# A change to a kernel

A Trainium2 kernel in Tile. Each change is traced through the code before it is run; then its result is given, and at the end why.

## The inputs

From the reference program:

~~~python
D_MODEL = 1024
BATCH = 1
SEQ = 256
DEPTH = 2
PLE_DIM = 256
DIFF_HEADS = 8
DIFF_HEAD_DIM = 64
DIFF_V_DIM = 2 * DIFF_HEAD_DIM
MLA_HEADS = 8
MLA_Q_RANK = 384
MLA_KV_RANK = 256
MLA_NOPE_DIM = 64
MLA_ROPE_DIM = 32
MLA_V_DIM = 64
ROPE_THETA = 10000.0
REL_BUCKETS = 32
REL_MAX_DIST = 128
DENSE_FF = 2816
N_EXPERTS = 8
TOP_K = 2
EXPERT_FF = 3584
EXPERT_BLOCK = 128
Q_BLOCK = 128
EPS = 1e-5
DEEPNORM_ALPHA = (2.0 * DEPTH) ** 0.25
DEEPNORM_BETA = (8.0 * DEPTH) ** -0.25
N_DENSE = (DEPTH + 1) // 2
N_MOE = DEPTH // 2
DIFF_Q_COLS = DIFF_HEADS * 2 * DIFF_HEAD_DIM
DIFF_K_COLS = DIFF_HEADS * 2 * DIFF_HEAD_DIM
DIFF_V_COLS = DIFF_HEADS * DIFF_V_DIM
GATE_COLS = 2 * D_MODEL
IN_SIZES = (DIFF_Q_COLS, DIFF_K_COLS, DIFF_V_COLS, MLA_Q_RANK, MLA_KV_RANK, MLA_ROPE_DIM, GATE_COLS)
IN_SPLIT_IDX = [sum(IN_SIZES[:j + 1]) for j in range(len(IN_SIZES) - 1)]
IN_COLS = sum(IN_SIZES)
kernel_name = "hybrid_diffattn_mla_gated_moe_deepnorm"
~~~

The reference program's inputs, by name, type and shape:

~~~text
x: float32 [1, 256, 1024]
p: float32 [2, 1, 256, 256]
positions: int32 [1, 256]
rel_bias_table: float32 [32, 8]
w_in: float32 [2, 1024, 5792]
b_gate: float32 [2, 2048]
lambda_q1: float32 [2, 64]
lambda_k1: float32 [2, 64]
lambda_q2: float32 [2, 64]
lambda_k2: float32 [2, 64]
diff_subln_g: float32 [2, 128]
mla_q_norm_g: float32 [2, 384]
w_uq: float32 [2, 384, 768]
mla_kv_norm_g: float32 [2, 256]
w_ukv: float32 [2, 256, 1024]
w_branch_diff: float32 [2, 1024, 1024]
w_branch_mla: float32 [2, 512, 1024]
w_out: float32 [2, 1024, 1024]
ln_mix_g: float32 [2, 1024]
ln_mix_b: float32 [2, 1024]
dense_w1: float32 [1, 1024, 2816]
dense_w3: float32 [1, 1024, 2816]
dense_w2: float32 [1, 2816, 1024]
router_w: float32 [1, 1024, 8]
expert_w1: float32 [1, 8, 1024, 3584]
expert_w3: float32 [1, 8, 1024, 3584]
expert_w2: float32 [1, 8, 3584, 1024]
w_ple_gate: float32 [2, 1024, 1024]
w_ple_proj: float32 [2, 256, 1024]
ln_ffn_g: float32 [2, 1024]
ln_ffn_b: float32 [2, 1024]
~~~

## The kernel

This version passes the check below. Parts that the changes do not touch are left out, as marked.

~~~python
import contextlib
import math
import numpy as np
import concourse.bass as bass
import concourse.tile as tile
from concourse import mybir
from concourse.masks import make_identity
F32 = mybir.dt.float32
F32R = mybir.dt.float32r
BF16 = mybir.dt.bfloat16
I32 = mybir.dt.int32
U32 = mybir.dt.uint32
AF = mybir.ActivationFunctionType
OP = mybir.AluOpType
AX = mybir.AxisListType
PSUM = bass.MemoryType.PSUM
D = 1024
T = 256
DEPTH = 2
KC = D // 128
H = 8
FF = 2816
NE = 8
EF = 3584
EPS = 1e-5
ALPHA = (2.0 * DEPTH) ** 0.25
# ... lines 27 to 30 left out
C_DQ, C_DK, C_DV, C_CQ, C_G = 0, 1024, 2048, 3072, 3744
BLK = (slice(0, 128), slice(128, 384))
MM_BUFS = 4
RAW_BUFS = 4
XRAW_BUFS = 2
HI_BUFS, XHI_BUFS = 3, 2
LO_BUFS, XLO_BUFS = 2, 2
MH_BUFS = 5
LCAP, SCAP = 128, 64
# ... lines 40 to 43 left out
    for _ in range(n):
# ... lines 45 to 49 left out
def shape_consts():
# ... lines 51 to 57 left out
    lo = np.array([np.min(n[bucket == i]) for i in b], np.float64)
    hi = np.array([np.max(n[bucket == i]) for i in b], np.float64)
    lo[0], hi[31] = -big, big
    c = np.zeros((128, 18), np.float32)
    c[:, 0] = np.tile(lo, 4)
    c[:, 1] = np.tile(hi, 4)
    c[:, 2:18] = inv[None, :]
    return c
class Net:
    def __init__(self, tc, ins, consts, out, tap=None):
        self.tc, self.nc, self.i, self.c, self.out = tc, tc.nc, ins, consts, out
        self.rsum = {}
# ... lines 70 to 76 stand in the diff
            raw = self.xp.tile([128, 2048], F32, name="raw", tag="xraw", bufs=XRAW_BUFS)
        else:
            raw = self.wp.tile([128, 2048], F32, name="raw", tag="raw", bufs=RAW_BUFS)
        self.turn += 1
        self.nc.sync.dma_start(raw[:, :a * b].rearrange("p (a b) -> p a b", a=a), src)
        return raw
    def parts(self, raw, a, b):
        nc = self.nc
        hi = self.wp.tile([128, 2048], F32R, name="whi", tag="whi", bufs=HI_BUFS)
        lo = self.wp.tile([128, 2048], F32R, name="wlo", tag="wlo", bufs=LO_BUFS)
        step = max(1, self.width // b) * b
        for c0 in range(0, a * b, step):
            s = slice(c0, min(c0 + step, a * b))
            self.latest = nc.scalar.copy(hi[:, s], raw[:, s])
            with self.after(self.hold.pop() if self.hold else None):
                nc.vector.tensor_tensor(lo[:, s], raw[:, s], hi[:, s], op=OP.subtract)
        return [[t[:, k * b:(k + 1) * b] for k in range(a)] for t in (hi, lo)]
    def stream(self, src, a, b):
        return self.parts(self.fetch(src, a, b), a, b)
    @staticmethod
    def rows(w, k0, nk, c0, ncol):
        return w[k0 * 128:(k0 + nk) * 128, c0:c0 + ncol].rearrange("(k p) n -> p k n", p=128)
    def mm3(self, ps, sh, sl, mh, ml, first, last):
        mm = self.nc.tensor.matmul
        mm(ps, sh, ml, start=first, stop=False)
        mm(ps, sh, mh, start=False, stop=False)
        mm(ps, sl, mh, start=False, stop=last)
    def after(self, i):
        return self.tc.issue_after(i.ins) if i else contextlib.nullcontext()
    def split(self, hi, lo, src):
        self.nc.scalar.copy(hi, src)
        self.nc.vector.tensor_tensor(lo, src, hi, op=OP.subtract)
    def rsqrt(self, y, s, n, d):
        nc = self.nc
        a = self.sp.tile([128, 16], F32, name="na", tag="na", bufs=3)[:, :n]
        nc.vector.tensor_scalar(a, s, -0.5 / d, -0.5 * EPS, op0=OP.mult, op1=OP.add)
        nc.vector.tensor_scalar(y.bitcast(I32), a.bitcast(I32), -0.5, RSQRT_MAGIC, op0=OP.mult, op1=OP.add)
        t = self.sp.tile([128, 16], F32, name="nt", tag="nt", bufs=3)[:, :n]
        for _ in range(3):
            if n == 1:
                nc.vector.scalar_tensor_tensor(t, y, a, y, op0=OP.mult, op1=OP.mult)
            else:
                nc.vector.tensor_tensor(t, y, y, op=OP.mult)
                nc.vector.tensor_tensor(t, t, a, op=OP.mult)
            nc.vector.scalar_tensor_tensor(y, t, 1.5, y, op0=OP.add, op1=OP.mult)
# ... lines 122 to 125 left out
        self.ident = cp.tile([128, 128], F32, name="ident")
# ... lines 127 to 135 left out
        for r0, nr, nm in ((0, 6, "mla_q_norm_g"), (6, 4, "mla_kv_norm_g"), (10, 2, "diff_subln_g")):
# ... lines 137 to 145 left out
        for c0 in (0, 256):
# ... lines 147 to 152 left out
        for a, nm in enumerate(("lambda_q1", "lambda_q2", "lambda_k1", "lambda_k2")):
# ... lines 154 to 169 left out
    def rope_tables(self):
        nc, cp, i = self.nc, self.cp, self.i
        with self.tc.tile_pool(name="rope", reuse_waits="tile", bufs=1) as rp:
# ... lines 173 to 205 left out
            self.cs = cp.tile([128, 2, 2, 16], F32, name="cs")
# ... lines 207 to 214 left out
        self.bias = self.bp.tile([128, H, 384], F32, name="bias")
# ... lines 216 to 221 left out
        parts = self.bparts = []
# ... lines 223 to 230 left out
        ih_, fh_ = (bp.tile([128, 768], F32, name=nm, tag="ed", bufs=2) for nm in ("bpi", "bpf"))
# ... lines 232 to 248 left out
    def bias_unit(self, u):
        nc, bp, fl = self.nc, self.mp, self.bpos
        lo, hi = self.cst[:, 0:1], self.cst[:, 1:2]
        qb, ng, k0, g0 = (0, 32, 320, 8 * u) if u < 4 else (1, 64, 256, 8 * (u - 4))
# ... lines 253 to 257 left out
        nc.vector.tensor_scalar(mx, d, lo, hi, op0=OP.max, op1=OP.min)
        nc.vector.tensor_tensor(oh, d, mx, op=OP.is_equal)
        ps = self.ap.tile([128, 512], F32, name="bps", tag="at")
# ... lines 261 to 266 left out
        if u in (3, 11):
            for c0 in ((0,) if u == 3 else (256,)):
                nc.gpsimd.affine_select(out=self.bias[:, :, c0:c0 + 128], in_=self.bias[:, :, c0:c0 + 128],
                                        pattern=[[0, H], [-1, 128]], compare_op=OP.is_ge, fill=NEG, base=0,
                                        channel_multiplier=1)
    def transpose_x(self, tb, cs=(0, 1)):
        nc = self.nc
        for k0 in (4 * c for c in cs):
            ps = self.ap.tile([128, 4, 128], F32, name="xps", tag="at")
            for k in range(4):
                nc.tensor.transpose(ps[:, k, :], self.x[:, tb, (k0 + k) * 128:(k0 + k + 1) * 128], self.ident)
            self.split(self.xh[:, k0:k0 + 4, tb * 128:(tb + 1) * 128],
                       self.xl[:, k0:k0 + 4, tb * 128:(tb + 1) * 128], ps)
    def new_xt(self):
        self.x2 = self.tp.tile([128, KC, 2, T], F32R, name="x2", tag="x2")
# ... lines 282 to 333 stand in the diff
            kk = k0 + k
            self.mm3(ps, lhs[0][:, kk, s], lhs[1][:, kk, s], hv[k], lv[k], kk == 0, kk == ntot - 1)
    def ws(self, ps, hv, lv, a, nk, rhs):
        cs = slice(a * 128, (a + 1) * 128)
        for k in range(nk):
            self.mm3(ps, hv[k][:, cs], lv[k][:, cs], rhs[0][:, k, :], rhs[1][:, k, :], k == 0, k == nk - 1)
    def wide(self, ps, hv, lv, a, nk, x2):
        mm = self.nc.tensor.matmul
        cs = slice(a * 128, (a + 1) * 128)
        both = ps.rearrange("p a b -> p (a b)")
        for k in range(nk):
            end = k == nk - 1
            hi = (both, hv[k][:, cs], x2[:, k].rearrange("p a b -> p (a b)"))
            lo = (ps[:, 0], lv[k][:, cs], x2[:, k, 0])
            for m, one in enumerate((lo, hi) if end else (hi, lo)):
                mm(*one, start=k == 0 and m == 0, stop=end and m == 1)
    def mixer(self, l):
        nc, i = self.nc, self.i
        w_in = i["w_in"][l]
        mp, sp = self.mp, self.sp
        xt = (self.xh, self.xl)
        first = l == 0
# ... lines 356 to 358 left out
        for c0, n in ((C_CQ, 384), (C_CQ + 384, 288)):
            pss = [self.mmp.tile([128, 512], F32, name="cps", tag="mm")[:, :n] for _ in range(2)]
            for k0 in (0, 4):
                hv, lv = self.ready.pop() if self.ready else self.stream(self.rows(w_in, k0, 4, c0, n), 4, n)
# ... lines 363 to 367 left out
        for j, (c0, n) in enumerate(((0, 384), (384, 288))):
# ... lines 369 to 371 left out
        for tb in range(2):
# ... lines 373 to 377 left out
        for tb in range(2):
# ... lines 379 to 411 left out
        vm = mp.tile([128, 2, H, 64], F32, name="vm", tag="vm")
# ... lines 413 to 419 left out
        hv, lv = self.stream(self.rows(i["w_ukv"][l], 0, 2, 0, 1024), 2, 1024)
# ... lines 421 to 431 left out
        for tb in range(2):
# ... lines 433 to 460 left out
        st = self.mla_scores(0, qt, kt)
# ... lines 462 to 473 left out
        gt = mp.tile([128, 2, 2 * D], F32, name="gt", tag="gt")
# ... lines 475 to 479 left out
                self.bg = mp.tile([128, 512], F32, name="bg", bufs=2)
# ... lines 481 to 493 left out
        st = self.diff_scores(l, 0, dq, dk)
        for h in range(H):
            e, rc = st
            if h + 1 < H:
                st = self.diff_scores(l, h + 1, dq, dk)
            pt = self.probs_t(e[:, 0])
            gates((h + 4) % 8)
            self.diff_out(h, pt, rc, v, oa, oss)
            if h % 4 == 3:
# ... lines 503 to 505 left out
                self.rsqrt(rv, ov, 8, 128)
# ... lines 507 to 509 left out
                for a in (0, 2):
                    ps = self.ap.tile([128, 2, T], F32, name="otp", tag="at")
                    for hh in range(2):
                        for tb in range(2):
                            nc.tensor.transpose(ps[:, hh, tb * 128:(tb + 1) * 128], oa[:, tb, h0 + a + hh, :], self.ident)
                    hs = slice(h0 + a, h0 + a + 2)
                    nc.scalar.mul(oth[:, hs], ps, self.sg[:, l:l + 1])
                    nc.vector.scalar_tensor_tensor(otl[:, hs], ps, self.sg[:, l:l + 1], oth[:, hs], op0=OP.mult, op1=OP.subtract)
        self.tap(f"oa{l}", oa)
        for g in (2, 3, 0, 1):
# ... lines 520 to 525 stand in the diff
        def branch(c, g, nm, lhs, ks):
            pss = [self.mmp.tile([128, 512], F32, name=nm, tag="mm") for _ in range(2)]
            gs = slice(g * D + c * 512, g * D + (c + 1) * 512)
            for k0 in range(0, ks, 4):
                hv, lv = self.stream(self.rows(i[("w_branch_diff", "w_branch_mla")[g]][l], k0, 4, c * 512, 512), 4, 512)
                for tb in range(2):
                    self.xs(pss[tb], hv, lv, k0, 4, tb, ks, lhs)
            for tb in range(2):
                nc.vector.tensor_tensor(gt[:, tb, gs], gt[:, tb, gs], pss[tb], op=OP.mult)
        def merged(c):
            cs = slice(c * 512, (c + 1) * 512)
            for tb in range(2):
                m = gt[:, tb, cs]
                nc.vector.tensor_tensor(m, m, gt[:, tb, D + c * 512:D + (c + 1) * 512], op=OP.add)
                ps = self.mmp.tile([128, 4, 128], F32, name="mtp", tag="mm")
                for q in range(4):
                    nc.tensor.transpose(ps[:, q, :], m[:, q * 128:(q + 1) * 128], self.ident)
                ts = slice(tb * 128, (tb + 1) * 128)
                self.split(mh[:, 4 * c:4 * c + 4, ts], ml[:, 4 * c:4 * c + 4, ts], ps)
        def wout(k0, g):
            return self.stream(self.rows(i["w_out"][l], k0, 4, g * 512, 512), 4, 512)
        branch(0, 1, "bbp", (obh, obl), 4)
        branch(0, 0, "bap", (oth, otl), KC)
        branch(1, 1, "bbp", (obh, obl), 4)
        merged(0)
        branch(1, 0, "bap", (oth, otl), KC)
        for g in range(2):
            w = wout(0, g)
            for tb in range(2):
                self.xs(acc[tb][g], *w, 0, 4, tb, KC, (mh, ml))
# ... lines 556 to 565 stand in the diff
        t = sp.tile([128, 4, 16], F32, name="rk", bufs=2)
        tt(t[:, 0], kr[:, 0:16], cos, op=OP.mult)
        tt(t[:, 1], kr[:, 16:32], sin, op=OP.mult)
        tt(t[:, 2], kr[:, 0:16], sin, op=OP.mult)
        tt(t[:, 3], kr[:, 16:32], cos, op=OP.mult)
        kd = ka[:, :, 64:96]
        tt(kd[:, :, 0:16], t[:, 0:1].to_broadcast([128, H, 16]), t[:, 1:2].to_broadcast([128, H, 16]), op=OP.subtract)
# ... lines 573 to 575 left out
        u = sp.tile([128, 4, H, 16], F32, name="rq", bufs=1)
# ... lines 577 to 582 left out
    def mla_scores(self, h, qt, kt):
        nc, sp = self.nc, self.sp
# ... lines 585 to 609 left out
    def diff_scores(self, l, h, dq, dk):
        nc, mp, sp = self.nc, self.mp, self.sp
        e = mp.tile([128, 2, 384], F32, name="ed", tag="ed", bufs=2)
# ... lines 613 to 615 left out
        for m in range(2):
# ... lines 617 to 625 left out
            for b, r in enumerate(BLK):
                self.exp = nc.scalar.activation(e[:, m, r], e[:, m, r], AF.Exp, bias=mx[:, m, b:b + 1],
                                                accum_out=sm[:, m, b:b + 1])
# ... lines 629 to 634 left out
    def diff_out(self, h, st, rc, v, oa, oss):
        o = self.av(st, v[:, :, h, :], 128, [(oa[:, b, h, :], rc[:, 0, b:b + 1]) for b in range(2)])
        for b in range(2):
            self.nc.scalar.activation(o[:, 2 + b, :], oa[:, b, h, :], AF.Square, accum_out=oss[:, h, b:b + 1])
    def probs_t(self, e):
        nc = self.nc
        pt = self.ap.tile([128, 4, 128], F32, name="ptp", tag="at")
        for j in range(3):
            nc.tensor.transpose(pt[:, j, :], e[:, j * 128:(j + 1) * 128], self.ident)
        st = self.mp.tile([128, 3, 128], F32, name="pts", tag="pts", bufs=2)
        nc.scalar.copy(st, pt[:, 0:3, :])
        return st
    def av(self, st, v, n, dst):
        nc = self.nc
        o = self.ap.tile([128, 4, 128], F32, name="avp", tag="at")
        nc.tensor.matmul(o[:, 0, :n], st[:, 0, :], v[:, 0, :], start=True, stop=True)
        nc.tensor.matmul(o[:, 1, :n], st[:, 1, :], v[:, 0, :], start=True, stop=False)
        nc.tensor.matmul(o[:, 1, :n], st[:, 2, :], v[:, 1, :], start=False, stop=True)
# ... lines 653 to 676 stand in the diff
    def gate_add(self, pr, pss, g):
        nc = self.nc
        for tb in range(2):
            gs = slice(g * 512, (g + 1) * 512)
            sg = self.mp.tile([128, 512], F32, name="plsg", tag="mh", bufs=3)
            nc.scalar.activation(sg, pss[tb], AF.Sigmoid)
            nc.vector.tensor_tensor(pr[:, tb, gs], pr[:, tb, gs], sg, op=OP.mult)
            nc.vector.scalar_tensor_tensor(self.x[:, tb, gs], self.x[:, tb, gs], ALPHA, pr[:, tb, gs],
                                           op0=OP.mult, op1=OP.add)
    def gate_ps(self):
        return [self.mmp.tile([128, 512], F32, name="plps", tag="mm") for _ in range(2)]
    def gate_mm(self, pss, w, n, tbs=(0, 1)):
        for tb in tbs:
            self.xs(pss[tb], *w, 4 * (n % 2), 4, tb, KC, (self.xh, self.xl))
    def ple_gate(self, l, pr):
        for g in range(2):
            pss = self.gate_ps()
# ... lines 694 to 696 left out
    def dense(self, j):
        nc, i, mp = self.nc, self.i, self.mp
        w1, w3, w2 = (i[k][j] for k in ("dense_w1", "dense_w3", "dense_w2"))
        blocks = [(c0, min(512, FF - c0)) for c0 in range(0, FF, 512)]
        acc = [[self.ap.tile([128, 512], F32, name="dacc", tag="at") for _ in range(2)] for _ in range(2)]
        def up(w, c0, n):
            pss = [self.mmp.tile([128, 512], F32, name="hps", tag="mm")[:, :n] for _ in range(2)]
            nk = 2048 // n
            for k0 in range(0, KC, nk):
                hv, lv = self.stream(self.rows(w, k0, nk, c0, n), nk, n)
# ... lines 707 to 719 left out
        def down(c0, n, hh, hl, between=None):
            r0 = c0 // 128
            w = [self.stream(self.rows(w2, r0 + q, 2, 0, D), 2, D) for q in range(0, n // 128, 2)]
            for tb in range(2):
                s = slice(tb * 128, (tb + 1) * 128)
                for q in range(n // 128):
                    for c in range(2):
                        cs = slice(c * 512, (c + 1) * 512)
                        hv, lv = w[q // 2]
# ... lines 729 to 735 left out
        prev, last = None, []
        for c0, n in blocks:
            pa = up(w1, c0, n)
            hs = []
            for tb in range(2):
                h = mp.tile([128, 512], F32, name="hf", bufs=4)
                nc.scalar.activation(h[:, :n], pa[tb], AF.Silu)
                hs.append(h)
            t = turned(prev[2], prev[1]) if prev else None
            pb = up(w3, c0, n)
            for tb in range(2):
                nc.vector.tensor_tensor(hs[tb][:, :n], hs[tb][:, :n], pb[tb], op=OP.mult)
            if prev:
# ... lines 749 to 757 stand in the diff
        self.first = []
    def route_tables(self):
        nc, rp = self.nc, self.rp
        self.io = rp.tile([128, 128], F32, name="io")
        nc.gpsimd.iota(self.io, pattern=[[1, 128]], base=0, channel_multiplier=0, allow_small_or_imprecise_dtypes=True)
        self.place = rp.tile([128, NP, 2], F32, name="place")
        nc.gpsimd.iota(self.place, pattern=[[1, NP], [NP, 2]], base=0, channel_multiplier=0,
                       allow_small_or_imprecise_dtypes=True)
        self.ut = self.mp.tile([128, 2, 128], BF16, name="ut")
        nc.gpsimd.memset(self.ut, 1.0)
        nc.gpsimd.affine_select(out=self.ut[:, 0, :], in_=self.ut[:, 0, :], pattern=[[1, 128]], compare_op=OP.is_gt,
                                fill=0.0, base=0, channel_multiplier=-1)
# ... lines 770 to 857 stand in the diff
        i8 = mp.tile([128, 2, 8], U32, name="i8")
        f8 = mp.tile([128, 2, 8], F32, name="f8")
        for tb in range(2):
            nc.vector.max(v8[:, tb], lg[:, tb])
        for tb in range(2):
            nc.vector.max_index(i8[:, tb], v8[:, tb], lg[:, tb])
        nc.vector.tensor_copy(f8, i8)
        eq = mp.tile([128, 2, 2, NE], F32, name="eq")
        m = mp.tile([128, 2, NE], F32, name="mem")
        self.mb = mp.tile([128, 2, NE], BF16, name="memb")
        nc.vector.tensor_tensor(eq, f8[:, :, 0:2, None].to_broadcast([128, 2, 2, NE]),
                                self.io[:, None, None, :NE].to_broadcast([128, 2, 2, NE]), op=OP.is_equal)
        nc.vector.tensor_tensor(self.mb, eq[:, :, 0], eq[:, :, 1], op=OP.add)
        nc.vector.tensor_tensor(m, eq[:, :, 0], eq[:, :, 1], op=OP.add)
        gg = mp.tile([128, 2, 2], F32, name="gg")
        nc.vector.tensor_tensor(gg[:, :, 1:2], v8[:, :, 1:2], v8[:, :, 0:1], op=OP.subtract)
        return m, gg, eq
    def counts(self):
        nc, ut, mb = self.nc, self.ut, self.mb
        ps = self.ap.tile([128, 512], F32, name="rkp", tag="at")
# ... lines 878 to 888 left out
    def rank(self, ps):
        nc, mp, rp = self.nc, self.mp, self.rp
        st = self.rst = mp.tile([128, 6, NE], F32, name="rst")
# ... lines 892 to 909 left out
        nc, mp, st = self.nc, self.mp, self.rst
# ... lines 911 to 916 left out
        for tb in range(2):
# ... lines 918 to 928 left out
        for tb in range(2):
# ... lines 930 to 945 left out
    def two(self, ps, st, mh, ml, first, last):
        mm = self.nc.tensor.matmul
        mm(ps, st, ml, start=first, stop=False)
        mm(ps, st, mh, start=False, stop=last)
    def plan(self, jobs):
        blocks = [(m, c0, min(1024, EF - c0)) for m in range(len(jobs)) for c0 in range(0, EF, 1024)]
        steps, prev = [], None
        for bi, (m, c0, n) in enumerate(blocks):
# ... lines 954 to 963 left out
        self.blocks, self.steps = self.plan(self.jobs)
        self.raws, self.expert = [], {}
        for _ in range(ahead):
            self.more()
    def more(self):
        t = len(self.raws)
        if t >= len(self.steps):
            return
        kind, bi, mat, k0, nk = self.steps[t]
        m, c0, n = self.blocks[bi]
        if m not in self.expert:
            q, role, _ = self.jobs[m]
            self.expert[m] = self.nc.values_load(self.meta[0:1, 2 * q + role:2 * q + role + 1],
                                                 engines=[mybir.EngineType.SP], min_val=0, max_val=NE - 1)
        if kind == "up":
            nm, r, c0 = ("expert_w1", "expert_w3")[mat], k0, c0
        else:
            nm, r, c0, n = "expert_w2", c0 // 128 + k0, 0, D
        w = self.i[nm][self.j][bass.ds(self.expert[m], 1), r * 128:(r + nk) * 128, c0:c0 + n]
        self.raws.append((self.fetch(w.rearrange("o (k p) n -> p (o k) n", p=128), nk, n), nk, n))
    def side(self, name, dt, turn, own, extra):
# ... lines 985 to 1001 stand in the diff
        mid, end = ({s: [] for s in range(len(steps) + 8)} for _ in range(2))
        first, last = {}, {}
        for s, (kind, bi, mat, k0, nk) in enumerate(steps):
            first.setdefault((kind, bi, mat), s)
            last[kind, bi, mat] = s
        self.his, self.los = [], []
        gs, ups, hid, accs, turn = {}, {}, {}, {}, {}
        def new_g(q):
            gs[q] = mp.tile([128, KC, 3, 128], F32R, name="g", bufs=2)
        order = list(dict.fromkeys(q for q, _, _ in self.jobs))
# ... lines 1012 to 1017 stand in the diff
            s0 = first["up", bi, 0]
            mid[s0 - 6].append(lambda q=q: self.select(q))
            mid[s0].append(lambda q=q: new_g(q))
            for x in range(4):
                end[s0 + x].append(lambda q=q, x=x: self.gather(gs[q], q, (2 * x, 2 * x + 1), wide))
        for bi, (m, c0, n) in enumerate(blocks):
            small, nb = self.jobs[m][2], n // 512
            s1, s3 = last["up", bi, 0], last["up", bi, 1]
            d0 = first["down", bi, 0]
            if small:
                for mat, s in ((0, s1), (1, s3)):
                    mid[s + 1].append(lambda bi=bi, mat=mat: self.lift(ups, hid, bi, mat))
            else:
                mid[s1 + 1].append(lambda bi=bi: self.gated(ups, hid, bi))
                mid[s3 + 1].append(lambda bi=bi: self.product(ups, hid, bi))
            if bi + 1 < len(blocks):
# ... lines 1034 to 1040 stand in the diff
                mid[t + (1 if short else 2)].append(lambda bi=bi: self.turn_mult(turn, bi))
                mid[t + (2 if short else 3)].append(lambda bi=bi: self.turn_small(turn, bi))
            else:
                mid[t + 1].append(lambda bi=bi: self.turn_large(turn, bi))
            if c0 + n == EF:
                d1 = last["down", bi, 0]
                over = m == len(self.jobs) - 1
                mid[max(d1 - 3, d0)].append(lambda m=m: self.sel_t(accs, m))
                x, y, z = (d1, d1, d1) if over else (d1 + 1, d1 + 1, d1 + 2)
                (end if over else mid)[x].append(lambda m=m: self.acc_split(accs, m))
                for part in range(1 if over else 4):
                    end[y if over else y + part].append(
                        lambda m=m, part=part, over=over: self.combine(accs, m, range(4) if over else (part,), done if over else None))
        ah, al = HI_BUFS + XHI_BUFS - 1, LO_BUFS + XLO_BUFS - 1
# ... lines 1055 to 1058 left out
        for s, (kind, bi, mat, k0, nk) in enumerate(steps):
# ... lines 1060 to 1064 left out
            m, c0, n = blocks[bi]
            q, role, small = self.jobs[m]
            hi, lo = self.his[s], self.los[s]
            if kind == "up":
                if k0 == 0:
                    ups[bi, mat] = [self.mmp.tile([128, 512], F32, name="mps", tag="mm") for _ in range(n // 512)]
                g = gs[q]
                for k in range(nk):
                    kk = k0 + k
                    for c in range(n // 512):
                        w = [t[:, k * n + c * 512:k * n + (c + 1) * 512] for t in (hi, lo)]
                        ends = kk == 0, kk == KC - 1
                        if small:
                            self.two(ups[bi, mat][c], g[:, kk, 1], *w, *ends)
                        else:
                            self.mm3(ups[bi, mat][c], g[:, kk, 0], g[:, kk, 2], *w, *ends)
            else:
# ... lines 1082 to 1096 stand in the diff
        return self.mp.tile([128, 512], F32, name="mh", bufs=self.mh)
    def lift(self, ups, hid, bi, mat):
        out = []
        for ps in ups.pop((bi, mat)):
            h = self.hidden()
            self.nc.scalar.copy(h, ps)
            out.append(h)
        hid.setdefault(bi, []).append(out)
    def gated(self, ups, hid, bi):
        hid[bi] = []
        for ps in ups.pop((bi, 0)):
            h = self.hidden()
            self.nc.scalar.activation(h, ps, AF.Silu)
            hid[bi].append(h)
    def product(self, ups, hid, bi):
        for h, ps in zip(hid[bi], ups.pop((bi, 1))):
            self.nc.vector.tensor_tensor(h, h, ps, op=OP.mult)
    def turn_pe(self, hid, turn, bi):
        nc = self.nc
        small = self.jobs[self.blocks[bi][0]][2]
        hs = hid.pop(bi)
        turn[bi] = {"ps": []}
# ... lines 1119 to 1131 left out
        for ps in turn[bi]["ps"]:
# ... lines 1133 to 1136 left out
        for s, ps in zip(turn[bi]["s"], turn[bi]["ps"]):
            self.nc.vector.tensor_tensor(s, s, ps[:, 1], op=OP.mult)
    def turn_small(self, turn, bi):
        hh = self.mp.tile([128, 2, 4, 128], F32R, name="hi", tag="hi", bufs=2)
        for n, s in enumerate(turn[bi]["s"]):
            self.split(hh[:, n, :, :SCAP], hh[:, n, :, SCAP:], s)
        turn[bi] = {"st": (hh,)}
    def turn_large(self, turn, bi):
        hh, hl = (self.mp.tile([128, 2, 4, 128], F32R, name=nm, tag=nm, bufs=2) for nm in ("hi", "lo"))
        for n, ps in enumerate(turn[bi]["ps"]):
            self.split(hh[:, n], hl[:, n], ps)
        turn[bi] = {"st": (hh, hl)}
    def sel_t(self, accs, m):
        q, _, small = self.jobs[m]
        st = accs[m]["st"] = self.mp.tile([128, T], F32R, name="selt", bufs=2)
        ps = self.ap.tile([128, 512], F32, name="stp", tag="at")
        c0 = LCAP * small
        for tb in range(2):
            self.nc.tensor.transpose(ps[:, tb * 128:(tb + 1) * 128], self.sel[:, tb, q, c0:c0 + 128].bitcast(F32), self.ident)
        self.nc.scalar.copy(st, ps[:, :T])
    def acc_split(self, accs, m):
        yh, yl = (self.mp.tile([128, D], F32R, name=nm, tag=nm, bufs=2) for nm in ("hi", "lo"))
        for c in range(2):
            self.split(yh[:, c * 512:(c + 1) * 512], yl[:, c * 512:(c + 1) * 512], accs[m]["acc"][c])
        accs[m]["y"] = yh, yl
    def combine(self, accs, m, parts, done):
        nc = self.nc
        q, role, _ = self.jobs[m]
        st, (yh, yl) = accs[m]["st"], accs[m]["y"]
        for part in parts:
            tb, c = part // 2, part % 2
            cs = slice(c * 512, (c + 1) * 512)
            ps = self.ap.tile([128, 512], F32, name="cbp", tag="at")
            nc.tensor.matmul(ps, st[:, tb * 128:(tb + 1) * 128], yh[:, cs], start=True, stop=False)
            nc.tensor.matmul(ps, st[:, tb * 128:(tb + 1) * 128], yl[:, cs], start=False, stop=True)
            kw = {"accum_out": self.rsum[tb][:, c:c + 1]} if done else {}
            gate = self.info[:, 2 + tb, 2 * q + role:2 * q + role + 1]
# ... lines 1174 to 1181 stand in the diff
            self.run(self.finish)
        over = nc.values_load(self.meta[0:1, 2 * NE:], min_val=0, max_val=T)
        with tc.If(over > 0):
            for r in (0, 1, 2, NP, NP + 1, NP + 2):
                q, role = r % NP, r // NP
                cap = SCAP if role else LCAP
                n = nc.values_load(self.meta[0:1, NE + 2 * q + role:NE + 2 * q + role + 1], min_val=0, max_val=T)
                with tc.If(n > cap):
                    for tb in range(2):
                        nc.vector.tensor_scalar(self.sel[:, tb, q, :LCAP], self.io, float(cap),
                                                self.info[:, tb, 2 * q + role:2 * q + role + 1],
                                                op0=OP.add, op1=OP.is_equal)
                    self.begin(j, [(q, role, 0)])
                    self.run(None, False)
                    for tb in range(2):
# ... lines 1197 to 1204 stand in the diff
        return tc.tile_pool(name=name, bufs=1, reuse_waits="tile", **kw)
    with pool("const") as cp, pool("small") as sp, pool("weights") as wp, \
            tc.tile_pool(name="mm", bufs=MM_BUFS, space=PSUM) as mmp, tc.tile_pool(name="at", bufs=8 - MM_BUFS, space=PSUM) as ap:
        n.cp, n.sp, n.wp, n.mmp, n.ap = cp, sp, wp, mmp, ap
        with pool("bias") as n.bp, pool("xt") as n.tp:
            for l in range(DEPTH):
                with pool("mix") as n.mp:
                    if l == 0:
                        n.start()
# ... lines 1214 to 1222 stand in the diff
                        n.norm_and_transpose("ln_ffn", l)
                        n.tap(f"x{2 * l + 1}", n.x)
        l = 1
# ... lines 1226 to 1232 stand in the diff
                with pool("experts") as n.mp:
                    n.moe()
                n.xp = None
_INS = ["x", "p", "positions", "rel_bias_table", "w_in", "b_gate", "lambda_q1", "lambda_k1", "lambda_q2", "lambda_k2",
        "diff_subln_g", "mla_q_norm_g", "w_uq", "mla_kv_norm_g", "w_ukv", "w_branch_diff", "w_branch_mla", "w_out",
        "ln_mix_g", "ln_mix_b", "dense_w1", "dense_w3", "dense_w2", "router_w", "expert_w1", "expert_w3", "expert_w2",
        "w_ple_gate", "w_ple_proj", "ln_ffn_g", "ln_ffn_b"]
# ... lines 1240 to 1256 left out
~~~

## The check

Each version is built for the chip and then run in the instruction-level simulator with its race detector on. The run must end, and the outputs must be finite and agree with the reference within bounds. A version can fail by a data race, a semaphore race, a deadlock, NaN or inf, wrong values, a read of memory that it has not written, or a refusal by the build. The simulator fills memory that was never written with NaN and refuses most reads of bytes that still belong to an earlier tile. Tile gives a tile its slot at its first write; tiles of one tag take their slots in the order in which the code first writes them, while other ready work may be reordered; a deadlock over slots is found when the kernel is built.

## Change 1, to the kernel above

~~~diff
--- before.py
+++ after.py
@@ -70,7 +70,7 @@
         self.hold, self.first = [], []
         self.ready = []
         self.xp, self.turn, self.width = None, 0, 1024
-        self.mh, self.manual, self.lv = 3, False, {}
+        self.mh = 3
         self.tap = tap or (lambda name, ap: None)
     def fetch(self, src, a, b):
         if self.xp is not None and self.turn % (RAW_BUFS + XRAW_BUFS) < XRAW_BUFS:
@@ -282,52 +282,60 @@
         self.xh, self.xl = self.x2[:, :, 0], self.x2[:, :, 1]
     def load_gb(self, nm, l, pool, **kw):
         t = pool.tile([128, 2, D], F32, name="gb", **kw)
+        return self.fill_gb(nm, l, t)
+    def fill_gb(self, nm, l, t):
         for n, k in enumerate("gb"):
             s = self.i[f"{nm}_{k}"]
             self.nc.gpsimd.dma_start(t[:, n], bass.AP(tensor=s.tensor, offset=s.offset + l * D, ap=[[0, 128], [1, D]]))
         return t[:, 0], t[:, 1]
-    def finish(self, tb):
-        if tb == 0:
-            self.last = self.load_gb("ln_ffn", 1, self.mp, tag="g", bufs=2)
-            self.fu = self.mp.tile([128, 2, D], F32, name="fu", tag="g", bufs=2)
-        def store(tb, c):
-            cs = slice(c * 512, (c + 1) * 512)
-            self.nc.sync.dma_start(self.out[0, tb * 128:(tb + 1) * 128, cs], self.fu[:, tb, cs])
-        self.layernorm(tb, *self.last, self.fu, store, self.fu)
+    def finish_load(self):
+        self.last = self.load_gb("ln_ffn", 1, self.mp, tag="g", bufs=2)
+        self.fu = self.mp.tile([128, 2, D], F32, name="fu", tag="g", bufs=2)
+    def finish(self):
+        g, b = self.last
+        for tb in range(2):
+            self.ln_start(tb, g, self.fu)
+        self.ln_root(0, 2)
+        for tb in range(2):
+            for c in range(2):
+                cs = slice(c * 512, (c + 1) * 512)
+                self.ln_scale(tb, b, self.fu, c, self.fu)
+                self.nc.sync.dma_start(self.out[0, tb * 128:(tb + 1) * 128, cs], self.fu[:, tb, cs])
     def residual(self, tb, c, ps, f):
         xv = self.x[:, tb, c * 512:(c + 1) * 512]
         if c == 0:
             self.rsum[tb] = self.sp.tile([128, 2], F32, name="rsum", bufs=2)
         self.nc.vector.scalar_tensor_tensor(xv, xv, f, ps, op0=OP.mult, op1=OP.add,
                                             accum_out=self.rsum[tb][:, c:c + 1])
-    def layernorm(self, tb, g, b, u, after, out=None):
+    def layernorm(self, tb, g, b, u, after):
         self.ln_start(tb, g, u)
-        self.ln_end(tb, b, u, after, out)
-    def ln_start(self, tb, g, u):
+        with self.after(self.first[1] if self.first else None):
+            self.ln_root(tb)
+        for c in range(2):
+            i = self.ln_scale(tb, b, u, c)
+            if tb == 0:
+                self.hold = [i] * 4
+            after(tb, c)
+    def ln_start(self, tb, g, u, tag="mh"):
         nc, sp = self.nc, self.sp
         r = self.x[:, tb]
         s = self.rsum[tb]
         nm = sp.tile([128, 1], F32, name="lnm", bufs=2)
-        v = sp.tile([128, 1], F32, name="lv", bufs=2)
-        w = self.mp.tile([128, D], BF16, name="lnw", tag="mh", bufs=self.mh)
+        if tb == 0:
+            self.lv = sp.tile([128, 2], F32, name="lv", bufs=2)
+            self.ly = sp.tile([128, 2], F32, name="ly", bufs=2)
+        w = self.mp.tile([128, D], BF16, name="lnw", tag=tag, bufs=self.mh if tag == "mh" else 2)
         nc.vector.tensor_scalar(nm, s[:, 0:1], s[:, 1:2], -1.0 / D, op0=OP.add, op1=OP.mult)
         with self.after(self.first[0] if tb and self.first else None):
-            nc.scalar.activation(w, r, AF.Square, bias=nm, accum_out=v)
+            nc.scalar.activation(w, r, AF.Square, bias=nm, accum_out=self.lv[:, tb:tb + 1])
         nc.vector.scalar_tensor_tensor(u[:, tb], r, nm, g, op0=OP.add, op1=OP.mult)
-        self.lv[tb] = v
-    def ln_end(self, tb, b, u, after, out=None):
-        nc = self.nc
-        y = self.sp.tile([128, 1], F32, name="ly", bufs=2)
-        u, r = u[:, tb], self.x[:, tb]
-        out = r if out is None else out[:, tb]
-        with self.after(self.first[1] if self.first else None):
-            self.rsqrt(y, self.lv[tb], 1, D)
-        for c in range(2):
-            cs = slice(c * 512, (c + 1) * 512)
-            i = nc.vector.scalar_tensor_tensor(out[:, cs], u[:, cs], y, b[:, cs], op0=OP.mult, op1=OP.add)
-            if tb == 0 and out is r and not self.manual:
-                self.hold = [i] * 4
-            after(tb, c)
+    def ln_root(self, tb, n=1):
+        self.rsqrt(self.ly[:, tb:tb + n], self.lv[:, tb:tb + n], n, D)
+    def ln_scale(self, tb, b, u, c, out=None):
+        cs = slice(c * 512, (c + 1) * 512)
+        out = self.x if out is None else out
+        return self.nc.vector.scalar_tensor_tensor(out[:, tb, cs], u[:, tb, cs], self.ly[:, tb:tb + 1], b[:, cs],
+                                                   op0=OP.mult, op1=OP.add)
     def xs(self, ps, hv, lv, k0, nk, tb, ntot, lhs):
         s = slice(tb * 128, (tb + 1) * 128)
         for k in range(nk):
@@ -520,6 +528,7 @@
             gs = slice(g * 512, (g + 1) * 512)
             with self.tc.issue_after(self.exp.ins):
                 nc.scalar.activation(gt[:, :, gs], gt[:, :, gs], AF.Sigmoid)
+        self.ple_load(l)
         mh = mp.tile([128, KC, T], F32R, name="mh", tag="dq")
         ml = mp.tile([128, KC, T], F32R, name="ml", tag="dk")
         acc = [[self.ap.tile([128, 512], F32, name="yo", tag="at") for _ in range(2)] for _ in range(2)]
@@ -556,10 +565,26 @@
             if g == 0:
                 merged(1)
         w = [wout(4, g) for g in range(2)]
-        for tb in range(2):
-            for g in range(2):
-                self.xs(acc[tb][g], *w[g], 4, 4, tb, KC, (mh, ml))
-                self.residual(tb, g, acc[tb][g], ALPHA)
+        gbu = mp.tile([128, 2, 2, D], F32, name="gbu", tag="gt")
+        g, b = self.fill_gb("ln_mix", l, gbu[:, 0])
+        u = gbu[:, 1]
+        with self.tc.manual_schedule():
+            for tb in range(2):
+                for c in range(2):
+                    self.xs(acc[tb][c], *w[c], 4, 4, tb, KC, (mh, ml))
+            self.ple_product()
+            for c in range(2):
+                self.residual(0, c, acc[0][c], ALPHA)
+            self.ln_start(0, g, u, "bg")
+            self.residual(1, 0, acc[1][0], ALPHA)
+            self.ln_root(0)
+            self.ln_scale(0, b, u, 0)
+            self.residual(1, 1, acc[1][1], ALPHA)
+            self.ln_start(1, g, u, "bg")
+            self.ln_scale(0, b, u, 1)
+            self.ln_root(1)
+            for c in range(2):
+                self.ln_scale(1, b, u, c)
     def rope(self, tb, kr, qa, ka):
         tt, sp = self.nc.vector.tensor_tensor, self.sp
         cos, sin = (self.cs[:, s, tb, :] for s in (0, 1))
@@ -653,24 +678,33 @@
         nc.scalar.mul(dst[0][0], o[:, 0, :n], dst[0][1])
         nc.vector.tensor_scalar(dst[1][0], o[:, 1, :n], dst[1][1], None, op0=OP.mult)
         return o
-    def ple_proj(self, l):
-        nc, i = self.nc, self.i
-        pt = self.mp.tile([128, 2, 256], F32, name="pt")
-        nc.gpsimd.dma_start(pt, i["p"][l, 0].rearrange("(t p) c -> p t c", p=128))
-        pth = self.mp.tile([128, 2, T], F32R, name="pth")
-        ptl = self.mp.tile([128, 2, T], F32R, name="ptl")
+    def ple_load(self, l):
+        nc, mp = self.nc, self.mp
+        pt = mp.tile([128, 2, 256], F32, name="pt", tag="vm")
+        nc.gpsimd.dma_start(pt, self.i["p"][l, 0].rearrange("(t p) c -> p t c", p=128))
+        w = self.fetch(self.rows(self.i["w_ple_proj"][l], 0, 2, 0, D), 2, D).rearrange("p (a b) -> p a b", a=2)
+        wph, wpl = (mp.tile([128, 2, D], F32R, name=nm, tag=tag) for nm, tag in (("wph", "t1"), ("wpl", "t2")))
+        for k in range(2):
+            self.split(wph[:, k], wpl[:, k], w[:, k])
+        pth, ptl = (mp.tile([128, 2, T], F32R, name=nm, tag="ed", bufs=2) for nm in ("pth", "ptl"))
         ps = self.ap.tile([128, 2, T], F32, name="ptps", tag="at")
         for k in range(2):
             for tb in range(2):
                 nc.tensor.transpose(ps[:, k, tb * 128:(tb + 1) * 128], pt[:, tb, k * 128:(k + 1) * 128], self.ident)
-        self.first = [nc.scalar.copy(pth, ps), nc.vector.tensor_tensor(ptl, ps, pth, op=OP.subtract)]
+        self.split(pth, ptl, ps)
+        self.ple = (wph, wpl), (pth, ptl)
+    def ple_product(self):
+        w, p = self.ple
+        self.prs = {}
+        for tb in range(2):
+            for g in range(2):
+                ps = self.prs[tb, g] = self.mmp.tile([128, 512], F32, name="prps", tag="mm")
+                gs = slice(g * 512, (g + 1) * 512)
+                self.xs(ps, [w[0][:, k, gs] for k in range(2)], [w[1][:, k, gs] for k in range(2)], 0, 2, tb, 2, p)
+    def ple_out(self):
         pr = self.mp.tile([128, 2, D], F32, name="pr")
-        hv, lv = self.stream(self.rows(i["w_ple_proj"][l], 0, 2, 0, D), 2, D)
-        for tb in range(2):
-            for g in range(2):
-                ps = self.mmp.tile([128, 512], F32, name="prps", tag="mm")
-                self.xs(ps, [w[:, g * 512:(g + 1) * 512] for w in hv], [w[:, g * 512:(g + 1) * 512] for w in lv], 0, 2, tb, 2, (pth, ptl))
-                nc.scalar.copy(pr[:, tb, g * 512:(g + 1) * 512], ps)
+        for (tb, g), ps in self.prs.items():
+            self.nc.scalar.copy(pr[:, tb, g * 512:(g + 1) * 512], ps)
         return pr
     def gate_tile(self, l, n):
         return self.rows(self.i["w_ple_gate"][l], 4 * (n % 2), 4, (n // 2) * 512, 512), 4, 512
@@ -749,9 +783,9 @@
                 down(prev[0], prev[1], *t, (lambda: last.extend(turned(hs, n))) if c0 + n == FF else None)
             prev = (c0, n, hs)
         down(prev[0], prev[1], *last)
-    def norm_and_transpose(self, nm, l, u=None, gb=None):
-        u = self.mp.tile([128, 2, D], F32, name="lnu") if u is None else u
-        g, b = gb or self.load_gb(nm, l, self.mp, tag="gb")
+    def norm_and_transpose(self, nm, l):
+        u = self.mp.tile([128, 2, D], F32, name="lnu")
+        g, b = self.load_gb(nm, l, self.mp, tag="gb")
         self.new_xt()
         for tb in range(2):
             self.layernorm(tb, g, b, u, lambda tb, c: self.transpose_x(tb, (c,)))
@@ -770,88 +804,56 @@
         self.fold = rp.tile([128, 64], F32, name="fold")
     def before_moe(self, l, xp):
         nc, mp, rp, j = self.nc, self.mp, self.rp, l // 2
-        self.hold, self.first, self.manual = [], [], True
-        g, b = self.load_gb("ln_mix", l, rp, tag="sel")
-        u = rp.tile([128, 2, D], F32, name="lnu", tag="xtl")
-        pt = mp.tile([128, 2, 256], F32, name="pt")
-        nc.gpsimd.dma_start(pt, self.i["p"][l, 0].rearrange("(t p) c -> p t c", p=128))
+        self.hold, self.first = [], []
         rw = mp.tile([128, KC, NE], F32, name="rw")
         nc.gpsimd.dma_start(rw, self.rows(self.i["router_w"][j], 0, KC, 0, NE))
         self.route_tables()
-        raws = [self.fetch(self.rows(self.i["w_ple_proj"][l], 0, 2, 0, D), 2, D)]
-        raws += [self.fetch(*self.gate_tile(l, n)) for n in range(3)]
+        raws = [self.fetch(*self.gate_tile(l, n)) for n in range(4)]
+        self.xp, self.turn = xp, 0
+        rwh, rwl = (mp.tile([128, KC, NE], F32R, name=nm) for nm in ("rwh", "rwl"))
+        self.split(rwh, rwl, rw)
         nc.vector.tensor_tensor(self.fold, self.ident[:, 0:64], self.ident[:, 64:128], op=OP.add)
-        wph, wpl = (mp.tile([128, 2, D], F32R, name=nm) for nm in ("wph", "wpl"))
-        self.split(wph, wpl, raws[0].rearrange("p (a b) -> p a b", a=2))
-        raws.append(self.fetch(*self.gate_tile(l, 3)))
-        pth, ptl = (mp.tile([128, 2, T], F32R, name=nm) for nm in ("pth", "ptl"))
-        pps = self.ap.tile([128, 2, T], F32, name="ptps", tag="at")
-        for k in range(2):
-            for tb in range(2):
-                nc.tensor.transpose(pps[:, k, tb * 128:(tb + 1) * 128], pt[:, tb, k * 128:(k + 1) * 128], self.ident)
-        rwh, rwl = (mp.tile([128, KC, NE], F32R, name=nm) for nm in ("rwh", "rwl"))
-        pr = mp.tile([128, 2, D], F32, name="pr")
         self.new_xt()
-        todo = []
-        def proj(tb, g):
-            ps = self.mmp.tile([128, 512], F32, name="prps", tag="mm")
-            gs = slice(g * 512, (g + 1) * 512)
-            self.xs(ps, [wph[:, k, gs] for k in range(2)], [wpl[:, k, gs] for k in range(2)], 0, 2, tb, 2, (pth, ptl))
-            todo.append((pr[:, tb, gs], ps))
-        def out():
-            while todo:
-                nc.scalar.copy(*todo.pop(0))
-        self.ln_start(0, g, u)
-        self.ln_end(0, b, u, lambda tb, c: None)
-        self.ln_start(1, g, u)
-        nc.scalar.copy(pth, pps)
-        self.ln_end(1, b, u, lambda tb, c: None)
-        self.split(rwh, rwl, rw)
         self.transpose_x(0)
         self.transpose_x(1)
-        nc.vector.tensor_tensor(ptl, pps, pth, op=OP.subtract)
         self.tap(f"x{2 * l}", self.x)
         rps = self.ap.tile([128, 512], F32, name="rps", tag="at")
         for k in range(KC):
             self.mm3(rps[:NE, :T], rwh[:, k], rwl[:, k], self.xh[:, k, :], self.xl[:, k, :], k == 0, k == KC - 1)
-        m, gg, eq = self.choose(rps, lambda: proj(0, 0))
+        his, los = ([self.side(nm, F32R, n, own, extra) for n in range(4)]
+                    for nm, own, extra in (("whi", HI_BUFS, XHI_BUFS), ("wlo", LO_BUFS, XLO_BUFS)))
+        for n in range(2):
+            nc.scalar.copy(his[n], raws[n])
+        pr = self.ple_out()
+        for n in range(2, 4):
+            nc.scalar.copy(his[n], raws[n])
+        m, gg, eq = self.choose(rps)
+        nc.scalar.activation(gg[:, :, 1:2], gg[:, :, 1:2], AF.Exp)
         cps = self.counts()
-        out()
-        proj(0, 1)
         self.rank(cps)
-        self.xp, self.turn = xp, 0
+        for n in range(4):
+            nc.vector.tensor_tensor(los[n], raws[n], his[n], op=OP.subtract)
         self.begin(j)
-        gw = self.parts(raws[1], 4, 512)
-        out()
-        proj(1, 0)
-        proj(1, 1)
-        nc.scalar.activation(gg[:, :, 1:2], gg[:, :, 1:2], AF.Exp)
-        out()
-        pss = self.gate_ps()
-        self.gate_mm(pss, gw, 0)
+        gws = [[[t[n][:, k * 512:(k + 1) * 512] for k in range(4)] for t in (his, los)] for n in range(4)]
+        pss = [self.gate_ps() for _ in range(2)]
+        for n in range(4):
+            self.gate_mm(pss[n // 2], gws[n], n)
         self.places(cps, m, gg, eq)
         self.sel = rp.tile([128, 2, NP, 256], F32R, name="sel", tag="sel")
         self.select(0)
         self.xth = rp.tile([128, 2, D], F32R, name="xth")
         self.xtl = rp.tile([128, 2, D], F32R, name="xtl", tag="xtl")
-        gw = self.parts(raws[2], 4, 512)
         for tb in range(2):
             self.split(self.xth[:, tb], self.xtl[:, tb], self.x[:, tb])
-        self.gate_mm(pss, gw, 1)
-        gw = self.parts(raws[3], 4, 512)
-        self.gate_add(pr, pss, 0)
-        pss = self.gate_ps()
-        self.gate_mm(pss, gw, 2)
-        self.gate_mm(pss, self.parts(raws[4], 4, 512), 3)
-        self.gate_add(pr, pss, 1)
-    def choose(self, rps, while_here):
+        for g in range(2):
+            self.gate_add(pr, pss[g], g)
+    def choose(self, rps):
         nc, mp = self.nc, self.mp
         lt = mp.tile([NE, T], F32, name="lt")
         nc.vector.tensor_copy(lt, rps[:NE, :T])
         ps = self.ap.tile([128, 2, 256], F32, name="rtp", tag="at")
         for tb in range(2):
             nc.tensor.transpose(ps[:, tb, :NE], lt[:, tb * 128:(tb + 1) * 128], self.ident[:NE, :NE])
-        while_here()
         lg = mp.tile([128, 2, NE], F32, name="lg")
         nc.vector.tensor_copy(lg, ps[:, :, :NE])
         v8 = mp.tile([128, 2, 8], F32, name="v8")
@@ -985,17 +987,22 @@
         if turn % (own + extra) < extra:
             return self.xp.tile([128, 2048], dt, name=name, tag="x" + name, bufs=extra)
         return self.wp.tile([128, 2048], dt, name=name, tag=name, bufs=own)
+    def halves(self, s):
+        n = 2 if s >= len(self.steps) - 2 else 1
+        return [slice(k * 2048 // n, (k + 1) * 2048 // n) for k in range(n)]
     def cast_hi(self, s):
         if s < len(self.steps):
             raw, a, b = self.raws[s]
             hi = self.side("whi", F32R, s, HI_BUFS, XHI_BUFS)
-            self.nc.scalar.copy(hi, raw)
+            for p in self.halves(s):
+                self.nc.scalar.copy(hi[:, p], raw[:, p])
             self.his.append(hi)
     def cast_lo(self, s):
         if s < len(self.steps):
             raw, a, b = self.raws[s]
             lo = self.side("wlo", F32R, s, LO_BUFS, XLO_BUFS)
-            self.nc.vector.tensor_tensor(lo, raw, self.his[s], op=OP.subtract)
+            for p in self.halves(s):
+                self.nc.vector.tensor_tensor(lo[:, p], raw[:, p], self.his[s][:, p], op=OP.subtract)
             self.los.append(lo)
     def run(self, done=None, pairs=True):
         nc, mp, steps, blocks = self.nc, self.mp, self.steps, self.blocks
@@ -1012,6 +1019,8 @@
         wide = LCAP + SCAP if pairs else LCAP
         new_g(order[0])
         self.gather(gs[order[0]], order[0], range(KC), wide)
+        if done:
+            mid[len(steps) - 16].append(self.finish_load)
         for a, q in enumerate(order[1:]):
             m = [x for x, job in enumerate(self.jobs) if job[0] == q][0] - 1
             bi = [x for x, blk in enumerate(blocks) if blk[0] == m][2]
@@ -1034,7 +1043,7 @@
                 t = last["up", bi + 1, 0]
                 short = blocks[bi + 1][2] == 512
             else:
-                t, short = first["down", bi - 1, 0] + 1, True
+                t, short = first["down", bi - 1, 0], True
             end[t].append(lambda bi=bi: self.turn_pe(hid, turn, bi))
             if small:
                 mid[t + 1].append(lambda bi=bi: self.turn_silu(turn, bi))
@@ -1082,15 +1091,15 @@
                 if c0 == 0 and k0 == 0:
                     accs[m] = {"acc": [self.ap.tile([128, 512], F32, name="macc", tag="at") for _ in range(2)]}
                 st = turn[bi]["st"]
-                for c in range(2):
-                    for k in range(2):
-                        r = k0 + k
-                        w = [t[:, k * D + c * 512:k * D + (c + 1) * 512] for t in (hi, lo)]
-                        ends = c0 + r == 0, c0 // 128 + r == EF // 128 - 1
-                        if small:
-                            self.two(accs[m]["acc"][c], st[0][:, r // 4, r % 4], *w, *ends)
-                        else:
-                            self.mm3(accs[m]["acc"][c], st[0][:, r // 4, r % 4], st[1][:, r // 4, r % 4], *w, *ends)
+                order = [(c, k) for k in range(2) for c in range(2)]
+                for c, k in (order if len(self.halves(s)) == 2 else sorted(order)):
+                    r = k0 + k
+                    w = [t[:, k * D + c * 512:k * D + (c + 1) * 512] for t in (hi, lo)]
+                    ends = c0 + r == 0, c0 // 128 + r == EF // 128 - 1
+                    if small:
+                        self.two(accs[m]["acc"][c], st[0][:, r // 4, r % 4], *w, *ends)
+                    else:
+                        self.mm3(accs[m]["acc"][c], st[0][:, r // 4, r % 4], st[1][:, r // 4, r % 4], *w, *ends)
             for f in end[s]:
                 f()
     def hidden(self):
@@ -1174,8 +1183,7 @@
             nc.vector.scalar_tensor_tensor(self.x[:, tb, cs], ps, gate, self.x[:, tb, cs],
                                            op0=OP.mult, op1=OP.add, **kw)
         if done:
-            for tb in range(2):
-                done(tb)
+            done()
     def moe(self):
         nc, tc, j = self.nc, self.tc, self.j
         with tc.manual_schedule():
@@ -1197,8 +1205,7 @@
                         for c in range(2):
                             nc.vector.tensor_reduce(self.rsum[tb][:, c:c + 1], self.x[:, tb, c * 512:(c + 1) * 512],
                                                     op=OP.add, axis=AX.X)
-            for tb in range(2):
-                self.finish(tb)
+            self.finish()
 def body(tc, ins, consts, out, tap=None):
     n = Net(tc, ins, consts, out, tap)
     def pool(name, **kw):
@@ -1214,9 +1221,10 @@
                     n.mixer(l)
                 if l % 2 == 0:
                     with pool("ffn") as n.mp:
-                        gb = n.load_gb("ln_mix", l, n.mp, tag="gb")
-                        pr = n.ple_proj(l)
-                        n.norm_and_transpose("ln_mix", l, None, gb)
+                        n.new_xt()
+                        for tb in range(2):
+                            n.transpose_x(tb)
+                        pr = n.ple_out()
                         n.tap(f"x{2 * l}", n.x)
                         n.ple_gate(l, pr)
                         n.dense(l // 2)
@@ -1226,7 +1234,7 @@
         with pool("route") as n.rp:
             with pool("xraw") as xp:
                 with pool("pre") as n.mp, tc.manual_schedule():
-                    n.tp, n.width = n.mp, 2048
+                    n.tp = n.mp
                     n.before_moe(l, xp)
                 n.mh = MH_BUFS
                 n.rsum = {tb: sp.tile([128, 2], F32, name=f"rsl{tb}") for tb in range(2)}
~~~

### Trace

1. Hunks, in order.
- `__init__`: drops `manual` and the `lv` dict.
- `fill_gb`, `finish_load`, `finish`, `ln_*`: `lv` and `ly` become [128, 2]; the tag "g" tiles are created in `finish_load`; `lnw` takes a tag.
- `mixer`: adds `ple_load`; `gbu` under tag "gt"; a manual block with `ple_product`, residuals and layernorm.
- `ple_load`, `ple_product`, `ple_out`: tags "vm", "t1", "t2", "ed", "at", "raw"; four "mm" tiles carried past the pool "mix".
- `norm_and_transpose`: loses two arguments.
- `before_moe`: four raws, `side` tiles, two `gate_ps` pairs.
- `halves`, `cast_hi`, `cast_lo`: the last two steps are cast in halves.
- `run`: `finish_load` at `mid[len(steps) - 16]`; last `turn_pe` one step earlier; down matmul order.
- `combine`, `moe`: `done()` and `self.finish()` take no argument.
- `body`: layer 0 reordered; `width` stays 1024.

2. Tag "at" in the mixer (4 slots). Does `ptps` compete with the four `yo` tiles? `ple_load` writes `ptps` before `acc` is first written, and `split(pth, ptl, ps)` releases it. That split needs both "ed" slots, free after the last `diff_scores`. `wph` and `wpl` need "t1" and "t2", and `pt` needs "vm". The earlier users of these tags are left out.

3. Tag "gt". `gbu` is 2·2·1024·4 = 16384 bytes, equal to `gt` at 2·2048·4. The last reader of `gt` is `merged(1)`, before `gbu` in the code, and `merged(1)` needs nothing from `gbu`. `fill_gb` writes `gbu[:, 0]`; `ln_start` writes `u[:, tb]` before `ln_scale` reads it. `lnw` is 1024·2 = 2048 bytes with bufs 2, matching `bg` at 512·4.

4. Statistics. `ln_start(0, ...)` creates `lv` and `ly` and writes column 0. `ln_root(0)` reads column 0 only, and `ln_root(1)` follows `ln_start(1, ...)`. `residual(1, 0)` takes the second `rsum` slot, and `residual(1, 1)` precedes `ln_start(1)`. In `finish`, `ln_root(0, 2)` runs after both starts, on the n = 2 path of `rsqrt`. Each column is written before it is read.

5. Tag "mm" (MM_BUFS = 4). `ple_product` fills all four slots after `merged(1)` has freed `mtp`. In layer 0, `transpose_x` uses "at", freed by the residuals; `ple_out` then empties the four banks before `ple_gate` calls `gate_ps`. In layer 1, `ple_out` precedes `gate_ps()`, which takes 2·2 = 4 slots, all released by `gate_add`. The ScalarE copies in `ple_out` stand ahead of those matmuls' needs, so the cycle does not form.

6. `side` in `before_moe`. The four raws are fetched before `self.xp` is set, so they take the 4 "raw" slots. For "whi": turn % 5 < 2 sends n = 0, 1 to "xwhi" (2 slots) and n = 2, 3 to "whi" (3 slots). For "wlo": turn % 4 < 2 gives 2 + 2. All fit. Each gate tile is 4·512 = 2048 columns, so the whole-tile copy reads written bytes. `begin(j)` follows the subtracts that release the raws.

7. `halves`. A down step has nk = 2 and n = 1024, so half k is columns k·1024 onward, the same range as `k * D + c * 512`. Order (0,0), (1,0), (0,1), (1,1) as (c, k): each c has its own bank and still sees k = 0 before k = 1, so `ends` holds.

8. Last `turn_pe`. EF = 3584 gives blocks 1024, 1024, 1024, 512. The move to `end[first["down", bi - 1, 0]]` needs `product` or `lift` at `mid[s3 + 1]` to have run. If the downs of bi − 1 directly follow the last up of bi, that step is s3 + 1, and mid precedes end. The step order in `plan` is left out.

9. Tag "g" (2 slots) in the main run. `finish_load` creates `gb`, written at once by DMA, and `fu`, first written in `finish`. Steps per job: each 1024 block has 2·4 up steps and 4 down steps; the 512 block has 2·2 or so up and 2 down. Sixteen steps from the end lies inside the last job's ups, so the last `g` is live and `gb` takes the slot of the one before it. `fu` takes the last `g` slot after the final up. This fits.

10. The overflow branch. `self.run(None, False)` has `done` None, so `finish_load` is not scheduled. `new_g(order[0])` creates a new `g` tile in each of the six inner `tc.If` blocks. After them comes `self.finish()`, which reads `self.last` and writes `self.fu`. Before the change, `finish(0)` created fresh `gb` and `fu` tiles after those `g` tiles. Now `finish` reuses the tiles from the main run, so the last access of `gb` and `fu` lies after the six `g` tiles.

11. Slot count at the first inner block. Slot A holds `gb`, written at step len − 16 and read last in the closing `self.finish()`. Slot B holds `fu`, written in the main `finish` and accessed last in the closing `finish`. The new `g` needs a third slot of a tag with `bufs=2`. It can be granted only when `gb` or `fu` is released. Their release depends on the closing `finish`. That `finish` reads `self.x` and `rsum`, which `combine` and the `tensor_reduce` in the inner blocks write, and `combine` depends on matmuls that read `gs[q]`. So `g` waits for a release, the release waits for `finish`, and `finish` waits for `g`. Does the runtime condition avoid this? Slots are assigned at build time for all traced code, whether `over > 0` holds or not. No printed line creates new tag "g" tiles for the second `finish`: `finish_load` is reached only under `if done:`.

12. Remaining places. `self.first` stays empty, so its `after` edges are null contexts. `hold` is set only by `layernorm` with a VectorE instruction and is cleared in `before_moe`. Removing `pt`, `wph`, `wpl`, `pth`, `ptl` from "pre" frees space there. The "mix" pool reuses tags; its total cannot be formed from the printed lines.

13. Weighing. Steps 2 to 9 close, apart from the left-out users of "t1", "t2", "vm" and the order in `plan`. Step 11 is a cycle over the two "g" slots that holds on every schedule, and the build meets it when it allocates the first overflow `g`. A different refusal for tiles whose lifetime crosses `tc.If` is possible but not shown. The forecast is a deadlock over slots, found at build.

Verdict before the run: it deadlocks (chance of passing: 10 in 100).

### Result

The version deadlocked.

~~~text
DeadlockException: Deadlock detected!
Tile g_13863 (needed by I-13838, BassTileConditionalBlock from kernel.py::1197) is waiting for a slot of tag 'g' (without tag= or offset=, a tile's tag is its name) of pool 'experts' (bufs=2); all of that tag's slots are held by fu_13486, gb_13483.
If the tiles on a line above must be live at the same time, raise bufs= for their tag or give some of them another tag.
  line 1261, in kernel: with tile.TileContext(nc) as tc:
~~~

## Trying a fix

Step 11 found this: `fu_13486` and `gb_13483` hold both slots of tag 'g' (bufs=2) until the closing `self.finish()`, so `g_13863` never gets one. The closing call must load its own tiles after the inner blocks, leaving the main run's pair releasable before them.

~~~diff
--- before.py
+++ after.py
@@ -1206,4 +1206,5 @@
                             nc.vector.tensor_reduce(self.rsum[tb][:, c:c + 1], self.x[:, tb, c * 512:(c + 1) * 512],
                                                     op=OP.add, axis=AX.X)
+            self.finish_load()
             self.finish()
 def body(tc, ins, consts, out, tap=None):
~~~

The main pair of tag 'g' now ends with the main `finish`, so both slots are free for the six overflow tiles; the new `gb` and `fu` follow those. Two tiles fit bufs=2, and no space is added. The early load in the main run stays. The remaining risk is a race or wrong value that the refused build hid, above all in the carried "mm" tiles and the unprinted order in `plan`. A pass is likely. Chance of passing: 85 in 100.

The patched version passed the check.

The passing run confirms the cure: the closing `finish` now has its own `gb` and `fu`, so the branch can be allocated. The main run keeps its early load, and no part of the change is given up. The printed lines do not show whether the check's inputs make `over > 0`, so numbers computed through that branch are not proven, and the patched version was not run on a chip.

## Why change 1 failed

Tile grants a slot at a tile's first write and takes it back only after the tile's last access, for all traced code, conditional blocks included. A tag with `bufs=2` therefore holds two live tiles at most. Before the change, `finish` created fresh `gb` and `fu` under `if tb == 0:` on each use, so the earlier pair was released before the branch. The build stops before the simulator runs.

On a chip. The build stops while the instructions are being ordered, so no program exists and nothing reaches a chip.

The trace in hindsight. Steps 10 and 11 decided it and hold. Step 2 is wrong in a detail: the "ed" slots are not free after the last `diff_scores`, since `self.probs_t(e[:, 0])` still reads `e` after it. That read also stands before `ple_load` in the code, so the verdict does not change.

Step 9's step counts and its placing of `mid[len(steps) - 16]` inside the last job rest on `plan`, which is left out. Steps 2, 8 and 12 also rested on left-out lines: the users of "t1", "t2" and "vm", the step order and the "mix" total. The patched version differs from the failing one only in the added `self.finish_load()`, so its pass settles these doubts for the check. Step 13's doubt about a different refusal is settled too: the build reported the slot deadlock. The trace named no second fault, and the run showed none.

To carry over. When a tile's creation is hoisted out of a function that is called more than once, check whether a later call now extends the tile's life over code in between, conditional blocks included, and count the live tiles of that tag against `bufs` there.
